# A change to a kernel

A Trainium2 kernel in raw Bass. Each change is traced through the code before it is run; then its result is given, and at the end why.

## The inputs

From the reference program:

~~~python
D_MODEL = 1024
BATCH = 1
SEQ = 1024
DEPTH = 1
MIX_WIDTH = D_MODEL // 2
HG_KEY_DIM = 128
HG_HEADS = MIX_WIDTH // HG_KEY_DIM
HG_VAL_DIM = MIX_WIDTH // HG_HEADS
HG_KEY_WIDTH = HG_HEADS * HG_KEY_DIM
HG_WIDTH = HG_HEADS * HG_VAL_DIM
HG_CHUNK = 64
DIFF_HEAD_DIM = 64
DIFF_HEADS = MIX_WIDTH // (2 * DIFF_HEAD_DIM)
DIFF_QK_WIDTH = DIFF_HEADS * 2 * DIFF_HEAD_DIM
DIFF_V_WIDTH = DIFF_HEADS * 2 * DIFF_HEAD_DIM
Q_BLOCK = 128
IN_WIDTH = 2 * HG_KEY_WIDTH + 2 * HG_WIDTH + 2 * DIFF_QK_WIDTH + 2 * DIFF_V_WIDTH + 2 * D_MODEL
RMS_EPS = 1e-6
kernel_name = "hybrid_hgrn2_diffattn_gated_block"
_drawn_inputs = setup_inputs
def setup_inputs(seed: int = 0) -> dict:
    key = jax.random.key(seed)
    ks = jax.random.split(key, 20)
    f32 = jnp.float32
    n = lambda k, shape, s: jax.random.normal(k, shape, f32) * s
    return {
        "x": n(ks[0], (BATCH, SEQ, D_MODEL), 1.0),
        "c": n(ks[1], (BATCH, D_MODEL), 1.0),
        "w_ada": n(ks[2], (DEPTH, D_MODEL, 3 * D_MODEL), D_MODEL ** -0.5),
        "b_ada": n(ks[3], (DEPTH, 3 * D_MODEL), 0.01),
        "g_pre": 1.0 + n(ks[4], (DEPTH, D_MODEL), 0.02),
        "g_post": 1.0 + n(ks[5], (DEPTH, D_MODEL), 0.02),
        "w_in": n(ks[6], (DEPTH, D_MODEL, IN_WIDTH), D_MODEL ** -0.5),
        "lb_logits": n(ks[7], (DEPTH + 1, HG_KEY_WIDTH), 0.5),
        "hg_norm_gain": 1.0 + n(ks[8], (DEPTH, HG_WIDTH), 0.02),
        "lambda_q1": n(ks[9], (DEPTH, DIFF_HEAD_DIM), 0.1),
        "lambda_k1": n(ks[10], (DEPTH, DIFF_HEAD_DIM), 0.1),
        "lambda_q2": n(ks[11], (DEPTH, DIFF_HEAD_DIM), 0.1),
        "lambda_k2": n(ks[12], (DEPTH, DIFF_HEAD_DIM), 0.1),
        "diff_norm_gain": 1.0 + n(ks[13], (DEPTH, DIFF_V_WIDTH), 0.02),
        "w_branch_a": n(ks[14], (DEPTH, HG_WIDTH, D_MODEL), HG_WIDTH ** -0.5),
        "w_branch_b": n(ks[15], (DEPTH, DIFF_V_WIDTH, D_MODEL), DIFF_V_WIDTH ** -0.5),
        "w_out": n(ks[16], (DEPTH, D_MODEL, D_MODEL), D_MODEL ** -0.5),
    }
def setup_inputs(seed=0):
    import zlib
    import numpy as np
    out = dict(_drawn_inputs(seed))
    spreads = {}
    factors = {'b_ada': 3.826,
     'g_pre': 3.243,
     'g_post': 13.595,
     'hg_norm_gain': 31.342,
     'lambda_q1': 27.691,
     'lambda_k1': 41.558,
     'lambda_k2': 37.352,
     'diff_norm_gain': 38.007,
     'lambda_q2': 8.0}
    for name, (base, spread) in spreads.items():
        noise = np.random.default_rng([zlib.crc32(name.encode()), seed]).standard_normal(out[name].shape)
        drawn = base * np.exp(spread * noise) if base else spread * noise
        out[name] = __import__('jax').numpy.asarray(drawn.astype(out[name].dtype))
    for name, factor in factors.items():
        out[name] = (out[name] * factor).astype(out[name].dtype)
    return out
~~~

## The kernel

This version passes the check below. Parts that the changes do not touch are left out, as marked.

~~~python
from contextlib import ExitStack
import numpy as np
import concourse.bass as bass
from concourse import mybir
ALU = mybir.AluOpType
ACT = mybir.ActivationFunctionType
AX_X = mybir.AxisListType.X
F32 = mybir.dt.float32
F32R = mybir.dt.float32r
I32 = mybir.dt.int32
P = 128
D = 1024
S = 1024
KT = D // P
NT = S // P
HALF = 512
HEADS = 4
MIX = 512
LEVELS = [1, 2, 4, 8, 16, 32, 64]
EPS = 1e-6
LAM_INIT = 0.8 - 0.6 * 1.0
NEG = -1e30
BIG = 2.0 ** 64
DOWN = 2.0 ** -8
UP = 2.0 ** 16
RS = 2.0 ** -12
OVER = P / (RS * 2.0 ** 128)
RS_HALF = 2.0 ** -6
HEAD_KINDS = ["f", "q", "i", "hg", "dq", "dk", "dv", "dg"]
BASE = {"q": 0, "f": 512, "i": 1024, "hg": 1536, "dq": 2048, "dk": 2560, "dv": 3072, "dg": 3584,
        "ma": 4096, "mb": 5120}
SLOTS = 2 * len(HEAD_KINDS)
ROUNDS = HEADS + 2
TILES = ROUNDS * SLOTS // 2
BY_DVE = {"hg", "dq", "dk", "dg"}
def kind_of(j):
    r, k = divmod(j, len(HEAD_KINDS))
    if r < HEADS:
        return HEAD_KINDS[k], BASE[HEAD_KINDS[k]] + P * r
    name = "ma" if r == HEADS else "mb"
    return name, BASE[name] + P * k
def dve_reads(g):
    return sum(kind_of(n // 2)[0] in BY_DVE for n in range(g))
def units(r, s, v):
    out = []
    a = r - 1
    att = 0 <= a < HEADS
    rec = r < HEADS
    if v == 0:
        if att and s < 2:
            out.append(("ssa", a, s))
        if att and 2 <= s <= 9:
            out.append(("pv", a, s - 2))
        if att and 1 <= s <= 8:
            out.append(("tr", a, 2 * (s - 1)))
        if att and s <= 7:
            out.append(("qk", a, s))
        if rec:
            out += {10: [("lev", r, 6)], 11: [("lev", r, 8)], 12: [("vt", r, 1)], 13: [("kt", r, 1)],
                    14: [("dvt", r, 0), ("st", r, 1)], 15: [("o", r, 0)]}.get(s, [])
        if att and s in (11, 12):
            out.append(("ssb", a, s - 11))
    else:
        if att and 5 <= s <= 8:
            out.append(("tr", a, 2 * (s - 1) + 1))
        if rec:
            out += {4: [("lev", r, 0)], 5: [("lev", r, 1)], 6: [("lev", r, 2)], 7: [("lev", r, 3)],
                    8: [("lev", r, 4)], 9: [("lev", r, 5)], 10: [("lev", r, 7)], 11: [("vt", r, 0)],
                    12: [("kt", r, 0)], 13: [("st", r, 0)], 14: [("dvt", r, 1)], 15: [("o", r, 1)]}.get(s, [])
        if r >= HEADS and (r, s) != (HEADS, 0):
            out.append(("br", 0, SLOTS * (r - HEADS) + s - 1))
    return out
def all_units():
    out = [u for r in range(ROUNDS) for s in range(SLOTS) for v in range(2) for u in units(r, s, v)]
    return out + [("br", 0, 2 * SLOTS - 1)]
ORDER = all_units()
AT = {u: n for n, u in enumerate(ORDER)}
BANK_Y = {"ssa": "act", "pv": "act", "vt": "act", "kt": "act", "o": "act", "lev": "dve", "st": "dve", "br": "dve"}
BANK_X = {"tr": "act", "dvt": "act", "ssb": "act"}
ROOTS_A = {(r, s + (r < HEADS)): s - 1 for r in range(1, HEADS + 1) for s in (1, 2)}
O_SPLITS = {(HEADS, 0): [(0, 0), (0, 1), (0, 2)], (HEADS, 1): [(0, 3)], (HEADS, 2): [(0, 4)],
            (HEADS, 10): [(1, 0), (1, 1), (1, 2)], (HEADS, 12): [(1, 3)], (HEADS, 13): [(1, 4)]}
def before(u, names):
    return sum(x[0] in names for x in ORDER[:AT[u]])
def y_act(u):
    return before(u, [k for k, e in BANK_Y.items() if e == "act"])
def y_dve(u):
    return before(u, [k for k, e in BANK_Y.items() if e == "dve"])
def x_act(u):
    return before(u, list(BANK_X))
def build(nc, x, c, w_ada, b_ada, g_pre, g_post, w_in, lb_logits, hg_norm_gain, lambda_q1, lambda_k1,
          lambda_q2, lambda_k2, diff_norm_gain, w_branch_a, w_branch_b, w_out, out):
    ctx = ExitStack()
    with ctx:
        BLOCK = 4096
        START = 16512
        def block_at(name, at, n=1, dt=F32, shape=None):
            return nc.alloc_sbuf_tensor_at(name, shape or [P, n * 1024], dt, offset=START + int(at * BLOCK))
# ... lines 99 to 101 left out
        oa = block_at("oa", 16, 4)
        ob = block_at("ob", 20, 4)
# ... lines 104 to 109 left out
        kt = block_at("kt", 32)
        sc = block_at("sc", 33)
        v_tok = block_at("v_tok", 34)
        st = block_at("st", 35)
        gate_a = block_at("gate_a", 36)
        stage = block_at("stage", 37)
        gate_b = block_at("gate_b", 38)
        Y_AT = [34, 36, 37, 39, 40, 41, 42, 43]
# ... lines 118 to 124 left out
        f2 = block_at("f2", 50, 1, F32, [P, HALF])
# ... lines 126 to 130 left out
        p1 = block_at("p1", 48)
# ... lines 132 to 137 left out
        WO_AT = [38, 48, 49, 26, 27, 28, 29, 47]
# ... lines 139 to 142 left out
        def small(name, n, dt=F32):
            t = nc.alloc_sbuf_tensor_at(name, [P, n], dt, offset=small_at[0])
            small_at[0] += 4 * ((n + 7) // 8 * 8)
            return t
        ident = small("ident", P)
        causal = small("causal", P)
        ones = small("ones", P)
        cols = small("cols", 256)
        used = [0]
        def col(n):
            used[0] += n
            return cols[:, used[0] - n:used[0]]
# ... lines 155 to 158 left out
        gain_a, gain_b = col(HEADS), col(HEADS)
        lb_raw, lb_diff, lb, one_less_lb = col(2 * HEADS), col(HEADS), col(HEADS), col(HEADS)
        ss_x, r_x = col(NT), col(NT)
        f64_, f128_ = col(16), col(8)
# ... lines 163 to 176 left out
        pj = [ctx.enter_context(nc.psum_tensor(f"pj{n}", [P, HALF], F32)) for n in range(2)]
        sp = ctx.enter_context(nc.psum_tensor("sp", [P, 2, 1024], F32))
        bx = ctx.enter_context(nc.psum_tensor("bx", [P, HALF], F32))
        by = ctx.enter_context(nc.psum_tensor("by", [P, HALF], F32))
        def sem(name):
            return ctx.enter_context(nc.semaphore(name))
# ... lines 183 to 201 left out
        s_h = sem("s_h")
# ... lines 203 to 212 left out
        s_unit = {n: sem("s_u_" + n) for n in ("ssa", "pv", "tr", "ssb", "vt", "lev", "kt", "dvt", "st", "o", "br", "qk")}
        s_ya = sem("s_ya")
        s_yd = sem("s_yd")
# ... lines 216 to 220 left out
        s_upd = sem("s_upd")
        s_sqb = sem("s_sqb")
        s_clipa, s_clipb = sem("s_clipa"), sem("s_clipb")
        s_sqa = sem("s_sqa")
        s_rva, s_rvb = sem("s_rva"), sem("s_rvb")
        s_rta, s_rtb = sem("s_rta"), sem("s_rtb")
        s_oah = sem("s_oah")
        s_obh = sem("s_obh")
        s_wb = sem("s_wb")
# ... lines 230 to 260 left out
        def tr_count(tiles):
            h, i = divmod(tiles, NT)
            return 12 * h + i + max(0, i - 4)
        @block.sync
        def _(sp_):
# ... lines 266 to 275 left out
            for dst, src in small_loads:
                sp_.dma_start(dst, src).then_inc(s_small, 16)
            for t in range(NT):
                sp_.dma_start(x_in[:, t * D:(t + 1) * D], x_v[t * P:(t + 1) * P, :]).then_inc(s_xl[t], 16)
            for kt_ in range(KT):
                sp_.dma_start(ada[:, kt_ * 2 * D:(kt_ + 1) * 2 * D],
                              w_ada[0, kt_ * P:(kt_ + 1) * P, 0:2 * D]).then_inc(s_ada[kt_], 16)
            def load_w(j):
                _, base = kind_of(j)
                if j >= 2:
                    sp_.wait_ge(s_wlo, j - 1)
                sp_.dma_start(w_raw[j % 2][:, :].rearrange("p (k n) -> p k n", k=KT),
                              w_in_v[:, :, base:base + P]).then_inc(s_w[j % 2], 16)
            def load_wb(m):
                b, mm = divmod(m, KT)
                if m:
                    sp_.wait_ge(s_wblo, m)
                else:
                    sp_.wait_ge(s_upd, 8 * HEADS)
                    sp_.wait_ge(s_yd, 9 * HEADS)
                src = (w_branch_a if b == 0 else w_branch_b)[0].rearrange("(k p) n -> p k n", p=P)
                sp_.dma_start(wb_raw[:, :].rearrange("p (k n) -> p k n", k=HEADS),
                              src[:, :, mm * P:(mm + 1) * P]).then_inc(s_wb, 16)
            for j in range(TILES):
                load_w(j)
                if j == 1:
                    sp_.wait_ge(s_h, 2 * KT)
                    for kt_ in range(KT):
                        sp_.dma_start(ada_g[:, kt_ * D:(kt_ + 1) * D],
                                      w_ada[0, kt_ * P:(kt_ + 1) * P, 2 * D:3 * D]).then_inc(s_agl, 16)
                r, kk = divmod(j, 8)
                if j >= HEADS * 8:
                    load_wb(j - HEADS * 8)
            for m in range(KT):
                if m == 0:
                    sp_.wait_ge(s_obh, 2 * HEADS)
                if m == 3:
                    sp_.wait_ge(s_proj, ROUNDS * SLOTS)
                if m == 7:
                    sp_.wait_ge(s_unit["br"], 2 * SLOTS)
                sp_.dma_start(wo_raw[m][:, :], w_out[0, m * P:(m + 1) * P, :]).then_inc(s_wo[m], 16)
            for t in range(NT):
                if t == 0:
                    sp_.wait_ge(s_unit["br"], 32)
                if t >= 2:
                    sp_.wait_ge(s_fin, t - 1)
                sp_.dma_start(res[t % 2][:, :], x_v[t * P:(t + 1) * P, :]).then_inc(s_xr[t % 2], 16)
                if t >= 1:
                    sp_.wait_ge(s_fin, t)
                    sp_.dma_start(out_v[(t - 1) * P:t * P, :], y2n[(t - 1) % 2][:, :]).then_inc(s_out[(t - 1) % 2], 16)
            sp_.wait_ge(s_fin, NT)
            sp_.dma_start(out_v[(NT - 1) * P:NT * P, :], y2n[(NT - 1) % 2][:, :]).then_inc(s_out[(NT - 1) % 2], 16)
            for n in range(2):
                sp_.wait_ge(s_out[n], 16 * NT // 2)
        @block.gpsimd
        def _(pool):
            def select(t, view, pattern, base, mult, fill, op=ALU.is_ge):
                pool.affine_select(out=view, in_=view, compare_op=op, fill=fill, base=base,
                                   pattern=pattern, channel_multiplier=mult).then_inc(s_const, 1)
                done[0] += 1
# ... lines 336 to 357 left out
        N_CONST = 10 + 2 + 7 + 7
        @block.tensor
        def _(pe):
            def unit_start(u):
                if u[0] in BANK_X:
                    if x_act(u):
                        pe.wait_ge(s_xa, x_act(u))
                elif u[0] in BANK_Y:
                    if y_act(u):
                        pe.wait_ge(s_ya, y_act(u))
                    if y_dve(u):
                        pe.wait_ge(s_yd, y_dve(u))
            def unit(u):
# ... lines 371 to 417 left out
                elif name == "kt":
                    pe.wait_ge(s_upd, 8 * h + 8)
                    for kk in range(4):
                        cc = 4 * n + kk
                        last = pe.transpose(by[:, kk * P:(kk + 1) * P], k[:, cc * P:(cc + 1) * P], ident[:, :])
                elif name == "st":
                    pe.wait_ge(s_ya, y_act(("kt", h, n)) + 1)
                    for cc in range(4 * n, min(4 * n + 4, NT - 1)):
                        cs = slice(cc * P, (cc + 1) * P)
                        last = pe.matmul(by[:, (cc % 4) * P:(cc % 4 + 1) * P], kt[:, cs], v_tok[:, cs], start=True, stop=True)
                elif name == "o":
                    pe.wait_ge(s_yd, y_dve(("st", h, 1)) + 1)
                    for cc in range(4 * n, 4 * n + 4):
                        cs = slice(cc * P, (cc + 1) * P)
                        dst = by[:, (cc % 4) * P:(cc % 4 + 1) * P]
                        last = pe.matmul(dst, v_tok[:, cs], sc[:, cs], start=True, stop=(cc == 0))
                        if cc > 0:
                            last = pe.matmul(dst, st[:, (cc - 1) * P:cc * P], q[:, cs], start=False, stop=True)
                elif name == "ssa":
                    pe.wait_ge(s_sqa, 2 * h + n + 1)
                    last = pe.matmul(by[:, :], ones[:, :], stage[:, n * HALF:(n + 1) * HALF], start=True, stop=True)
                elif name == "ssb":
                    pe.wait_ge(s_sqb, 2 * h + n + 1)
                    last = pe.matmul(bx[:, :], ones[:, :], p1[:, n * HALF:(n + 1) * HALF], start=True, stop=True)
                elif name == "br":
                    b, mh = divmod(n, SLOTS)
                    half = mh % 2
                    pe.wait_ge(s_olo[b], 4 + half)
                    pe.wait_ge(s_wblo, n // 2 + 1)
                    for h4 in range(HEADS):
# ... lines 448 to 451 left out
                        last = pe.matmul(by[:, :], wl, o_hi[b][:, os_], start=False, stop=(h4 == HEADS - 1))
                last.then_inc(s_unit[name], 1)
            pe.wait_ge(s_const, N_CONST)
            for n in range(2 * KT):
# ... lines 456 to 522 left out
        def _(act):
# ... lines 524 to 539 left out
            for t in range(NT):
                act.activation(x_in[:, t * D:(t + 1) * D], x_in[:, t * D:(t + 1) * D], ACT.Copy,
                               scale=r_x[:, t:t + 1]).then_inc(s_xn, 1)
            for n in range(2 * KT):
                kk, half = n % KT, n // KT
                act.wait_ge(s_xtr, n + 1)
                act.activation(x_t[:, kk * S + half * HALF:kk * S + (half + 1) * HALF],
                               sp[:, (n % 4) // 2, (n % 2) * HALF:(n % 2 + 1) * HALF], ACT.Copy).then_inc(s_xt, 1)
            act.wait_ge(s_lamd, 1)
            act.activation(lam_exp, lam_sum, ACT.Exp).then_inc(s_lame, 1)
            for n in range(2 * KT):
                half, kk = divmod(n, KT)
                act.wait_ge(s_htmp, n + 1)
                act.activation(h_hi[:, kk * S + half * HALF:kk * S + (half + 1) * HALF], h_tmp[n % 2][:, 0:HALF],
                               ACT.Copy).then_inc(s_hhi, 1)
            def evict(g):
                name, _ = kind_of(g // 2)
                r, s = divmod(g, SLOTS)
                src = pj[g % 2]
                ts = slice((g % 2) * HALF, (g % 2 + 1) * HALF)
                act.wait_ge(s_proj, g + 1)
                if name == "f":
                    if r:
                        act.wait_ge(s_unit["st"], 2 * r)
                    act.activation(f[:, ts], src[:, :], ACT.Sigmoid)
                    act.activation(k[:, ts], src[:, :], ACT.Sigmoid, scale=-1.0).then_inc(s_pa, 1)
                elif name == "q":
                    if r:
                        act.wait_ge(s_unit["o"], 2 * r)
                    act.activation(q[:, ts], src[:, :], ACT.Copy).then_inc(s_pa, 1)
                elif name == "i":
                    if r:
                        act.wait_ge(s_oah, 2 * r)
                    act.activation(stage[:, ts], src[:, :], ACT.Copy).then_inc(s_pa, 1)
                elif name == "dv":
                    act.wait_ge(s_unit["vt"], 2 * (r + 1))
                    act.activation(stage[:, ts], src[:, :], ACT.Copy).then_inc(s_pa, 1)
                elif name in ("hg", "dg"):
                    if r:
                        act.wait_ge(s_oah if name == "hg" else s_obh, 2 * r)
                    act.activation((gate_a if name == "hg" else gate_b)[:, ts], src[:, :], ACT.Sigmoid).then_inc(s_pa, 1)
                elif name == "dq":
                    if r:
                        act.wait_ge(s_unit["qk"], 16 * r)
                    else:
                        act.wait_ge(s_agd, KT)
                    for m in range(2):
                        last = act.activation(q_st[m][0:64, ts], src[64 * m:64 * m + 64, :], ACT.Copy)
                    last.then_inc(s_pa, 1)
                elif name == "dk":
                    for m in range(2):
                        act.activation(k_hh[m][0:64, ts], src[64 * m:64 * m + 64, :], ACT.Copy)
                        last = act.activation(k_hh[m][64:P, ts], src[64 * m:64 * m + 64, :], ACT.Copy)
                    last.then_inc(s_pa, 1)
                else:
                    n = g - SLOTS * HEADS
                    if n:
                        act.wait_ge(s_ysum, n)
                    else:
                        act.wait_ge(s_upd, 8 * HEADS)
                    act.activation(sig[:, :], src[:, :], ACT.Sigmoid).then_inc(s_pa, 1)
            def unit(u):
                name, h, n = u
                if name == "qk":
                    i, w = n, (n + 1) * P
                    for m in range(2):
                        no = NT * h + i
                        act.wait_ge(s_max, 2 * no + m + 1)
                        if m == 0 and no >= 2:
                            act.wait_ge(s_unit["tr"], tr_count(no - 1))
                        if m == 1 and i > 0:
                            act.wait_ge(s_comb, no)
                        if m == 1 and i == 0 and h > 0:
                            act.wait_ge(s_obh, 2 * h)
                        dst = p0[i % 2] if m == 0 else p1
                        act.activation(dst[:, 0:w], sp[:, m, 0:w], ACT.Exp, bias=nm[:, 2 * (i % 2) + m:2 * (i % 2) + m + 1],
                                       scale=0.125, accum_out=den[:, 2 * (i % 2) + m:2 * (i % 2) + m + 1]).then_inc(s_exp, 1)
                elif name == "tr":
                    i, half = divmod(n, 2)
                    w = min(4, i + 1 - 4 * half) * P
                    act.wait_ge(s_unit["tr"], before(u, ["tr"]) + 1)
                    if half == 0 and NT * h + i > 0:
                        act.wait_ge(s_unit["pv"], NT * h + i)
                    act.activation(at[:, half * HALF:half * HALF + w], bx[:, 0:w], ACT.Copy).then_inc(s_xa, 1)
                elif name == "pv":
                    act.wait_ge(s_unit["pv"], NT * h + n + 1)
                    act.activation(ob[:, h * S + n * P:h * S + (n + 1) * P], by[:, 0:P], ACT.Copy).then_inc(s_ya, 1)
                elif name == "vt":
                    act.wait_ge(s_unit["vt"], 2 * h + n + 1)
                    act.activation(v_tok[:, n * HALF:(n + 1) * HALF], by[:, :], ACT.Copy).then_inc(s_ya, 1)
                elif name == "dvt":
                    act.wait_ge(s_unit["dvt"], 2 * h + n + 1)
                    act.activation(va_tok[:, n * HALF:(n + 1) * HALF], bx[:, :], ACT.Copy).then_inc(s_xa, 1)
                elif name == "kt":
                    act.wait_ge(s_unit["kt"], 2 * h + n + 1)
                    act.activation(kt[:, n * HALF:(n + 1) * HALF], by[:, :], ACT.Copy).then_inc(s_ya, 1)
                elif name == "o":
                    act.wait_ge(s_unit["o"], 2 * h + n + 1)
                    act.activation(oa[:, h * S + n * HALF:h * S + (n + 1) * HALF], by[:, :], ACT.Copy).then_inc(s_ya, 1)
                    if n == 1:
                        for z in range(2):
                            act.wait_ge(s_clipa, 2 * h + z + 1)
                            zs = slice(z * HALF, (z + 1) * HALF)
                            act.activation(stage[:, zs], stage[:, zs], ACT.Square, scale=DOWN).then_inc(s_sqa, 1)
                elif name == "ssa":
                    act.wait_ge(s_unit["ssa"], 2 * h + n + 1)
                    act.activation(stage[:, n * HALF:(n + 1) * HALF], by[:, :], ACT.Copy).then_inc(s_ya, 1)
                elif name == "ssb":
                    act.wait_ge(s_unit["ssb"], 2 * h + n + 1)
                    act.activation(p1[:, n * HALF:(n + 1) * HALF], bx[:, :], ACT.Copy).then_inc(s_xa, 1)
                elif name == "br" and n >= SLOTS and n % 2 == 1:
                    m = (n - SLOTS) // 2
                    act.wait_ge(s_ysum, n + 1)
                    act.activation(y_hi[m][:, :], y[m][:, :], ACT.Copy).then_inc(s_yhi, 1)
            def root(rv, rt, buf, h, n):
                act.wait_ge(rv, 2 * h + n + 1)
                zs = slice(n * HALF, (n + 1) * HALF)
                act.activation(buf[:, zs], buf[:, zs], ACT.Sqrt).then_inc(rt, 1)
            def wb_high(m):
                act.wait_ge(s_wb, 16 * (m + 1))
                if m:
                    act.wait_ge(s_unit["br"], 2 * m)
                act.activation(wb_hi[:, :], wb_raw[:, :], ACT.Copy).then_inc(s_wbhi, 1)
            def o_high(b, n):
                done = (s_oah, s_obh)[b]
                cut = slice(n * S, (n + 1) * S) if n < 3 else slice(3 * S + (n - 3) * HALF, 3 * S + (n - 2) * HALF)
                act.wait_ge(done, 2 * (n + 1) if n < 3 else 4 + n)
                act.activation(o_hi[b][:, cut], (oa, ob)[b][:, cut], ACT.Copy).then_inc(s_ohi[b], 1)
            for g in range(ROUNDS * SLOTS):
                r, s = divmod(g, SLOTS)
                if g:
                    evict(g - 1)
                for u in units(r, s, 0):
                    unit(u)
                if (r, s) in ROOTS_A:
                    root(s_rva, s_rta, stage, r - 1, ROOTS_A[r, s])
                if 1 <= r <= HEADS and s in (12, 13):
                    root(s_rvb, s_rtb, p1, r - 1, s - 12)
                for b, n in O_SPLITS.get((r, s), []):
                    o_high(b, n)
                if r >= HEADS and s % 2 == 1:
                    wb_high(KT * (r - HEADS) + s // 2)
                for u in units(r, s, 1):
                    unit(u)
                if 1 <= r <= HEADS and s == 9:
                    for z in range(2):
                        act.wait_ge(s_clipb, 2 * (r - 1) + z + 1)
                        zs = slice(z * HALF, (z + 1) * HALF)
                        act.activation(p1[:, zs], p1[:, zs], ACT.Square, scale=DOWN).then_inc(s_sqb, 1)
            evict(ROUNDS * SLOTS - 1)
            unit(("br", 0, 2 * SLOTS - 1))
            for kk in range(KT):
                act.wait_ge(s_wo[kk], 16)
                act.activation(wo_hi[:, kk * D:(kk + 1) * D], wo_raw[kk][:, :], ACT.Copy).then_inc(s_wohi, 1)
            act.wait_ge(s_gb, 1)
            act.activation(gp_row[:, 0:HALF], bx[:, :], ACT.Copy)
            act.activation(gp_row[:, HALF:D], by[:, :], ACT.Copy).then_inc(s_gpr, 1)
            for t in range(NT):
                act.wait_ge(s_y2, t + 1)
                if t:
                    act.wait_ge(s_y2s, t)
                act.activation(sq_o[:, :], sp[:, t % 2, :], ACT.Square, accum_out=ss_o[:, t:t + 1]).then_inc(s_y2s, 1)
                act.wait_ge(s_ro, t + 1)
                act.activation(r_o[:, t:t + 1], r_o[:, t:t + 1], ACT.Sqrt).then_inc(s_rsqo, 1)
        @block.vector
        def _(dve):
            seq = [0]
            def then(ins):
                seq[0] += 1
                ins.then_inc(s_dv, 1)
                dve.wait_ge(s_dv, seq[0])
# ... lines 711 to 741 left out
            def h_part(n):
                half, kk = divmod(n, KT)
                return kk, slice(kk * S + half * HALF, kk * S + (half + 1) * HALF)
            def h_low(n):
                dve.wait_ge(s_hhi, n + 1)
                _, ks = h_part(n)
                dve.tensor_tensor(h_lo[:, ks], h_tmp[n % 2][:, 0:HALF], h_hi[:, ks].bitcast(F32), ALU.subtract).then_inc(s_h, 1)
# ... lines 749 to 763 left out
            def evict(g):
                name, _ = kind_of(g // 2)
                r, s = divmod(g, SLOTS)
                src = pj[g % 2]
                ts = slice((g % 2) * HALF, (g % 2 + 1) * HALF)
                if name == "f":
                    dve.wait_ge(s_pa, g + 1)
                    dve.tensor_scalar(f[:, ts], f[:, ts], one_less_lb[:, r:r + 1], lb[:, r:r + 1], ALU.mult, ALU.add)
                    dve.tensor_scalar(k[:, ts], k[:, ts], one_less_lb[:, r:r + 1], None, ALU.mult).then_inc(s_f, 1)
                elif name in ("hg", "dg"):
                    dve.wait_ge(s_pa, g + 1)
                    gate = gate_a if name == "hg" else gate_b
                    dve.tensor_tensor(gate[:, ts], gate[:, ts], src[:, :], ALU.mult).then_inc(s_pd, 1)
                elif name == "dq":
                    dve.wait_ge(s_pa, g + 1)
                    for m in range(2):
                        last = dve.tensor_tensor(q_st[m][64:P, ts], src[64 * m:64 * m + 64, :],
                                                 q_st[m][0:64, ts].bitcast(F32), ALU.subtract)
                    last.then_inc(s_pd, 1)
                elif name == "dk":
                    dve.wait_ge(s_pa, g + 1)
                    for m in range(2):
                        for half in range(2):
                            hp = slice(64 * half, 64 * half + 64)
                            last = dve.tensor_tensor(k_ll[m][hp, ts], src[64 * m:64 * m + 64, :],
                                                     k_hh[m][0:64, ts].bitcast(F32), ALU.subtract)
                    last.then_inc(s_pd, 1)
            def update(h, g):
                fs = {1: f[:, :], 2: f2[:, :], 4: f[:, 0:256], 8: f[:, 256:384], 16: f[:, 384:448], 32: f[:, 448:480],
                      64: f64_, 128: f128_}
                pairs = fs[g].rearrange("p (b s) -> p b s", s=2)
                dve.tensor_tensor(fs[2 * g], pairs[:, :, 0], pairs[:, :, 1], ALU.mult)
                qv = q[:, :].rearrange("p (b s j) -> p b s j", s=2, j=g)[:, :, 1, :]
                kv = k[:, :].rearrange("p (b s j) -> p b s j", s=2, j=g)[:, :, 0, :]
                shape = [P, 512 // g, g]
                dve.tensor_tensor(qv, qv, pairs[:, :, 0:1].to_broadcast(shape), ALU.mult)
                dve.tensor_tensor(kv, kv, pairs[:, :, 1:2].to_broadcast(shape), ALU.mult).then_inc(s_upd, 1)
            def unit(u):
                name, h, n = u
                if name == "qk":
                    i, w = n, (n + 1) * P
                    for m in range(2):
                        dve.wait_ge(s_unit["qk"], 2 * (NT * h + i) + m + 1)
                        diag = sp[:, m, i * P:(i + 1) * P]
                        then(dve.tensor_tensor(diag, diag, causal[:, :], ALU.add))
# ... lines 809 to 811 left out
                elif name == "lev":
                    dve.wait_ge(s_unit["lev"], 9 * h + n + 1)
                    if n < 2:
                        if n == 0 and h:
                            dve.wait_ge(s_unit["o"], 2 * h)
                        dst = sc[:, n * HALF:(n + 1) * HALF].rearrange("p (c t) -> p c t", c=4)
                        src = by[:, :].rearrange("p (c t) -> p c t", c=4)
                        dve.tensor_tensor(dst, src, ident[:, :].rearrange("p (a t) -> p a t", a=1).to_broadcast([P, 4, P]),
                                          ALU.mult).then_inc(s_yd, 1)
                        if n == 1:
                            dve.wait_ge(s_f, 2 * h + 2)
                            dve.tensor_tensor(q[:, :], q[:, :], f[:, :], ALU.mult).then_inc(s_upd, 1)
                    else:
                        g = LEVELS[n - 2]
                        dve.wait_ge(s_yd, y_dve(u))
                        dst = sc[:, :].rearrange("p (c b s j) -> p c b s j", c=NT, s=2, j=g)[:, :, :, 1, :]
                        mask = masks[n - 2][:, :].bitcast(I32).rearrange("p (a b j) -> p a b j", a=1, j=g)
                        src = by[:, :].rearrange("p (c b j) -> p c b j", c=NT, j=g)
                        dve.copy_predicated(dst, mask.to_broadcast([P, NT, 64 // g, g]), src).then_inc(s_yd, 1)
                        dve.wait_ge(s_upd, 8 * h + n - 1)
                        update(h, g)
                elif name == "st":
                    dve.wait_ge(s_unit["st"], 2 * h + n + 1)
                    if n == 0:
                        dve.wait_ge(s_upd, 8 * h + 8)
                    for cc in range(4 * n, min(4 * n + 4, NT - 1)):
                        dst, src = st[:, cc * P:(cc + 1) * P], by[:, (cc % 4) * P:(cc % 4 + 1) * P]
# ... lines 839 to 842 left out
                                                           in1=src, op0=ALU.mult, op1=ALU.add)
                        then(ins)
                    dve.tensor_copy(t_o, f128_[:, 0:1]).then_inc(s_yd, 1)
                elif name == "o":
                    dve.wait_ge(s_ya, y_act(u) + 1)
                    zs = slice(n * HALF, (n + 1) * HALF)
                    dve.tensor_scalar(stage[:, zs], oa[:, h * S + n * HALF:h * S + (n + 1) * HALF], BIG, -BIG,
                                      ALU.min, ALU.max).then_inc(s_clipa, 1)
                elif name in ("ssa", "ssb"):
                    buf = stage if name == "ssa" else p1
                    if name == "ssa":
                        dve.wait_ge(s_ya, y_act(u) + 1)
                    else:
                        dve.wait_ge(s_xa, x_act(u) + 1)
                    zs = slice(n * HALF, (n + 1) * HALF)
                    then(dve.tensor_scalar(buf[:, zs], buf[:, zs], UP * RS / P, EPS * RS, ALU.mult, ALU.add))
                    then(dve.reciprocal(buf[:, zs], buf[:, zs]))
                    dve.scalar_tensor_tensor(out=buf[:, zs], in0=buf[:, zs], scalar=OVER, in1=buf[:, zs], op0=ALU.is_gt,
                                             op1=ALU.mult).then_inc(s_rva if name == "ssa" else s_rvb, 1)
                elif name == "br":
                    m, half = divmod(n % SLOTS, 2)
                    dve.wait_ge(s_unit["br"], n + 1)
                    dve.wait_ge(s_pa, SLOTS * HEADS + n + 1)
                    ys = y[m][:, half * HALF:(half + 1) * HALF]
                    if n < SLOTS:
                        dve.tensor_tensor(ys, by[:, :], sig[:, :], ALU.mult).then_inc(s_yd, 1)
                        dve.wait_ge(s_yd, y_dve(u) + 1)
                        dve.tensor_copy(t_o, sig[:, 0:1]).then_inc(s_ysum, 1)
                    else:
                        dve.tensor_tensor(sig[:, :], by[:, :], sig[:, :], ALU.mult).then_inc(s_yd, 1)
                        dve.wait_ge(s_yd, y_dve(u) + 1)
                        dve.tensor_tensor(ys, ys, sig[:, :], ALU.add).then_inc(s_ysum, 1)
            def y_low(m):
                dve.wait_ge(s_yhi, m + 1)
                dve.tensor_tensor(y_lo[m][:, :], y[m][:, :], y_hi[m][:, :].bitcast(F32),
                                  ALU.subtract).then_inc(s_ylo, 1)
            def wb_low(m):
                dve.wait_ge(s_wbhi, m + 1)
                dve.tensor_tensor(wb_lo[:, :], wb_raw[:, :], wb_hi[:, :].bitcast(F32), ALU.subtract).then_inc(s_wblo, 1)
            def o_low(b, n):
                cut = slice(n * S, (n + 1) * S) if n < 3 else slice(3 * S + (n - 3) * HALF, 3 * S + (n - 2) * HALF)
                dve.wait_ge(s_ohi[b], n + 1)
                dve.tensor_tensor(o_lo[b][:, cut], (oa, ob)[b][:, cut], o_hi[b][:, cut].bitcast(F32),
                                  ALU.subtract).then_inc(s_olo[b], 1)
            def combine(h, i):
                w, pair = (i + 1) * P, 2 * (i % 2)
                dve.wait_ge(s_exp, 2 * (NT * h + i) + 2)
                then(dve.reciprocal(rden[:, 0:2], den[:, pair:pair + 2]))
                then(dve.tensor_tensor(c1, rden[:, 1:2], neg_lam, ALU.mult))
                then(dve.tensor_scalar(p1[:, 0:w], p1[:, 0:w], c1, None, ALU.mult))
                dve.scalar_tensor_tensor(out=p0[i % 2][:, 0:w], in0=p0[i % 2][:, 0:w], scalar=rden[:, 0:1], in1=p1[:, 0:w],
                                         op0=ALU.mult, op1=ALU.add).then_inc(s_comb, 1)
            def finish(rt, o, gain, gate, h, n, done):
                dve.wait_ge(rt, 2 * h + n + 1)
                buf = stage if o is oa else p1
                zs = slice(n * HALF, (n + 1) * HALF)
                os_ = o[:, h * S + n * HALF:h * S + (n + 1) * HALF]
                then(dve.tensor_tensor(os_, os_, buf[:, zs], ALU.mult))
                dve.scalar_tensor_tensor(out=os_, in0=os_, scalar=gain[:, h:h + 1], in1=gate[:, zs],
                                         op0=ALU.mult, op1=ALU.mult).then_inc(done, 1)
            for g in range(ROUNDS * SLOTS):
                r, s = divmod(g, SLOTS)
                a = r - 1
                if g:
                    evict(g - 1)
                late = [u for u in units(r, s, 0) if u[0] == "ssa" and r < HEADS]
                for u in units(r, s, 0):
                    if u not in late:
                        unit(u)
                if r == 0 and s == 4:
                    dve.wait_ge(s_agl, 16 * KT)
                    for kk in range(KT):
                        row = ada_g[:, kk * D:(kk + 1) * D]
                        if kk == 0:
                            dve.tensor_scalar(acc_g[:, :], row, c_silu[:, 0:1], None, ALU.mult).then_inc(s_agd, 1)
                        else:
                            dve.wait_ge(s_agd, kk)
                            dve.scalar_tensor_tensor(out=acc_g[:, :], in0=row, scalar=c_silu[:, kk:kk + 1], in1=acc_g[:, :],
                                                     op0=ALU.mult, op1=ALU.add).then_inc(s_agd, 1)
                if r == 0 and s == 10:
                    dve.wait_ge(s_gps, 1)
                    then(dve.tensor_tensor(gate_col, bx[:, 0:KT], b_gate, ALU.add))
                    dve.tensor_tensor(gate_col, gate_col, post_col, ALU.mult).then_inc(s_gp, 1)
                if (r, s) in ROOTS_A:
                    finish(s_rta, oa, gain_a, gate_a, a, ROOTS_A[r, s], s_oah)
                if 1 <= r <= HEADS and s in (12, 13):
                    finish(s_rtb, ob, gain_b, gate_b, a, s - 12, s_obh)
                for b, n in O_SPLITS.get((r, s), []):
                    o_low(b, n)
                if r >= HEADS and s % 2 == 1:
                    wb_low(KT * (r - HEADS) + s // 2)
                if r == HEADS + 1 and s >= 3 and s % 2 == 1:
                    y_low((s - 3) // 2)
                for u in units(r, s, 1):
                    unit(u)
                if 1 <= r <= HEADS and s <= 7:
                    combine(a, s)
                for u in late:
                    unit(u)
                if 1 <= r <= HEADS and s == 9:
                    dve.wait_ge(s_ya, y_act(("pv", a, 7)) + 1)
                    for z in range(2):
                        dve.tensor_scalar(p1[:, z * HALF:(z + 1) * HALF], ob[:, a * S + z * HALF:a * S + (z + 1) * HALF],
                                          BIG, -BIG, ALU.min, ALU.max).then_inc(s_clipb, 1)
            unit(("br", 0, 2 * SLOTS - 1))
            y_low(KT - 1)
# ... lines 949 to 967 left out
_INS = ["x", "c", "w_ada", "b_ada", "g_pre", "g_post", "w_in", "lb_logits", "hg_norm_gain", "lambda_q1", "lambda_k1",
        "lambda_q2", "lambda_k2", "diff_norm_gain", "w_branch_a", "w_branch_b", "w_out"]
def kernel(**inputs):
# ... lines 971 to 974 left out
    for name in _INS:
        a = np.ascontiguousarray(inputs[name])
        arrays[f"in_{name}"] = a
        args.append(nc.dram_tensor(f"in_{name}", a.shape, mybir.dt.from_np(a.dtype), kind="ExternalInput").ap())
    out = nc.dram_tensor("out_x", inputs["x"].shape, F32, kind="ExternalOutput").ap()
# ... lines 980 to 983 left out
~~~

## The check

Each version is built for the chip and then run in the instruction-level simulator with its race detector on. The run must end, and the outputs must be finite and agree with the reference within bounds. A version can fail by a data race, a semaphore race, a deadlock, NaN or inf, wrong values, a read of memory that it has not written, or a refusal by the build. The simulator fills memory that was never written with NaN and refuses most reads of bytes that still belong to an earlier tile.

## Change 1, to the kernel above

~~~diff
--- before.py
+++ after.py
@@ -47,8 +47,6 @@
     att = 0 <= a < HEADS
     rec = r < HEADS
     if v == 0:
-        if att and s < 2:
-            out.append(("ssa", a, s))
         if att and 2 <= s <= 9:
             out.append(("pv", a, s - 2))
         if att and 1 <= s <= 8:
@@ -56,8 +54,8 @@
         if att and s <= 7:
             out.append(("qk", a, s))
         if rec:
-            out += {10: [("lev", r, 6)], 11: [("lev", r, 8)], 12: [("vt", r, 1)], 13: [("kt", r, 1)],
-                    14: [("dvt", r, 0), ("st", r, 1)], 15: [("o", r, 0)]}.get(s, [])
+            out += {8: [("lev", r, 4)], 9: [("lev", r, 6)], 10: [("lev", r, 8)], 11: [("vt", r, 1)], 12: [("kt", r, 1)],
+                    13: [("st", r, 1)], 14: [("dvt", r, 0), ("o", r, 1)], 15: [("ssa", r, 1)]}.get(s, [])
         if att and s in (11, 12):
             out.append(("ssb", a, s - 11))
     else:
@@ -65,8 +63,8 @@
             out.append(("tr", a, 2 * (s - 1) + 1))
         if rec:
             out += {4: [("lev", r, 0)], 5: [("lev", r, 1)], 6: [("lev", r, 2)], 7: [("lev", r, 3)],
-                    8: [("lev", r, 4)], 9: [("lev", r, 5)], 10: [("lev", r, 7)], 11: [("vt", r, 0)],
-                    12: [("kt", r, 0)], 13: [("st", r, 0)], 14: [("dvt", r, 1)], 15: [("o", r, 1)]}.get(s, [])
+                    8: [("lev", r, 5)], 9: [("lev", r, 7)], 10: [("vt", r, 0)], 11: [("kt", r, 0)],
+                    12: [("st", r, 0)], 13: [("o", r, 0)], 14: [("dvt", r, 1), ("ssa", r, 0)]}.get(s, [])
         if r >= HEADS and (r, s) != (HEADS, 0):
             out.append(("br", 0, SLOTS * (r - HEADS) + s - 1))
     return out
@@ -77,9 +75,8 @@
 AT = {u: n for n, u in enumerate(ORDER)}
 BANK_Y = {"ssa": "act", "pv": "act", "vt": "act", "kt": "act", "o": "act", "lev": "dve", "st": "dve", "br": "dve"}
 BANK_X = {"tr": "act", "dvt": "act", "ssb": "act"}
-ROOTS_A = {(r, s + (r < HEADS)): s - 1 for r in range(1, HEADS + 1) for s in (1, 2)}
-O_SPLITS = {(HEADS, 0): [(0, 0), (0, 1), (0, 2)], (HEADS, 1): [(0, 3)], (HEADS, 2): [(0, 4)],
-            (HEADS, 10): [(1, 0), (1, 1), (1, 2)], (HEADS, 12): [(1, 3)], (HEADS, 13): [(1, 4)]}
+O_SPLITS = {(HEADS, 0): [(0, 0), (0, 1), (0, 2), (0, 3), (0, 4)],
+            (HEADS, 13): [(1, 0)], (HEADS, 14): [(1, 1), (1, 3)], (HEADS, 15): [(1, 2), (1, 4)]}
 def before(u, names):
     return sum(x[0] in names for x in ORDER[:AT[u]])
 def y_act(u):
@@ -291,16 +288,16 @@
                 if m:
                     sp_.wait_ge(s_wblo, m)
                 else:
-                    sp_.wait_ge(s_upd, 8 * HEADS)
-                    sp_.wait_ge(s_yd, 9 * HEADS)
+                    sp_.wait_ge(s_yd, y_dve(("st", HEADS - 1, 0)))
                 src = (w_branch_a if b == 0 else w_branch_b)[0].rearrange("(k p) n -> p k n", p=P)
                 sp_.dma_start(wb_raw[:, :].rearrange("p (k n) -> p k n", k=HEADS),
                               src[:, :, mm * P:(mm + 1) * P]).then_inc(s_wb, 16)
             for j in range(TILES):
                 load_w(j)
-                if j == 1:
-                    sp_.wait_ge(s_h, 2 * KT)
-                    for kt_ in range(KT):
+                if 1 <= j <= 3:
+                    if j == 1:
+                        sp_.wait_ge(s_h, 2 * KT)
+                    for kt_ in range(3 * (j - 1), min(3 * j, KT)):
                         sp_.dma_start(ada_g[:, kt_ * D:(kt_ + 1) * D],
                                       w_ada[0, kt_ * P:(kt_ + 1) * P, 2 * D:3 * D]).then_inc(s_agl, 16)
                 r, kk = divmod(j, 8)
@@ -435,7 +432,7 @@
                             last = pe.matmul(dst, st[:, (cc - 1) * P:cc * P], q[:, cs], start=False, stop=True)
                 elif name == "ssa":
                     pe.wait_ge(s_sqa, 2 * h + n + 1)
-                    last = pe.matmul(by[:, :], ones[:, :], stage[:, n * HALF:(n + 1) * HALF], start=True, stop=True)
+                    last = pe.matmul(by[:, :], ones[:, :], k[:, n * HALF:(n + 1) * HALF], start=True, stop=True)
                 elif name == "ssb":
                     pe.wait_ge(s_sqb, 2 * h + n + 1)
                     last = pe.matmul(bx[:, :], ones[:, :], p1[:, n * HALF:(n + 1) * HALF], start=True, stop=True)
@@ -561,6 +558,7 @@
                 if name == "f":
                     if r:
                         act.wait_ge(s_unit["st"], 2 * r)
+                        act.wait_ge(s_oah, 2 * r)
                     act.activation(f[:, ts], src[:, :], ACT.Sigmoid)
                     act.activation(k[:, ts], src[:, :], ACT.Sigmoid, scale=-1.0).then_inc(s_pa, 1)
                 elif name == "q":
@@ -569,7 +567,7 @@
                     act.activation(q[:, ts], src[:, :], ACT.Copy).then_inc(s_pa, 1)
                 elif name == "i":
                     if r:
-                        act.wait_ge(s_oah, 2 * r)
+                        act.wait_ge(s_unit["dvt"], 2 * r)
                     act.activation(stage[:, ts], src[:, :], ACT.Copy).then_inc(s_pa, 1)
                 elif name == "dv":
                     act.wait_ge(s_unit["vt"], 2 * (r + 1))
@@ -636,14 +634,12 @@
                 elif name == "o":
                     act.wait_ge(s_unit["o"], 2 * h + n + 1)
                     act.activation(oa[:, h * S + n * HALF:h * S + (n + 1) * HALF], by[:, :], ACT.Copy).then_inc(s_ya, 1)
-                    if n == 1:
-                        for z in range(2):
-                            act.wait_ge(s_clipa, 2 * h + z + 1)
-                            zs = slice(z * HALF, (z + 1) * HALF)
-                            act.activation(stage[:, zs], stage[:, zs], ACT.Square, scale=DOWN).then_inc(s_sqa, 1)
+                    act.wait_ge(s_clipa, 2 * h + n + 1)
+                    zs = slice(n * HALF, (n + 1) * HALF)
+                    act.activation(k[:, zs], k[:, zs], ACT.Square, scale=DOWN).then_inc(s_sqa, 1)
                 elif name == "ssa":
                     act.wait_ge(s_unit["ssa"], 2 * h + n + 1)
-                    act.activation(stage[:, n * HALF:(n + 1) * HALF], by[:, :], ACT.Copy).then_inc(s_ya, 1)
+                    act.activation(k[:, n * HALF:(n + 1) * HALF], by[:, :], ACT.Copy).then_inc(s_ya, 1)
                 elif name == "ssb":
                     act.wait_ge(s_unit["ssb"], 2 * h + n + 1)
                     act.activation(p1[:, n * HALF:(n + 1) * HALF], bx[:, :], ACT.Copy).then_inc(s_xa, 1)
@@ -669,18 +665,19 @@
                 r, s = divmod(g, SLOTS)
                 if g:
                     evict(g - 1)
+                if r >= HEADS and s % 2 == 1:
+                    wb_high(KT * (r - HEADS) + s // 2)
                 for u in units(r, s, 0):
                     unit(u)
-                if (r, s) in ROOTS_A:
-                    root(s_rva, s_rta, stage, r - 1, ROOTS_A[r, s])
+                for u in units(r, s, 1):
+                    unit(u)
+                if r < HEADS and s == 15:
+                    root(s_rva, s_rta, k, r, 0)
+                    root(s_rva, s_rta, k, r, 1)
                 if 1 <= r <= HEADS and s in (12, 13):
                     root(s_rvb, s_rtb, p1, r - 1, s - 12)
                 for b, n in O_SPLITS.get((r, s), []):
                     o_high(b, n)
-                if r >= HEADS and s % 2 == 1:
-                    wb_high(KT * (r - HEADS) + s // 2)
-                for u in units(r, s, 1):
-                    unit(u)
                 if 1 <= r <= HEADS and s == 9:
                     for z in range(2):
                         act.wait_ge(s_clipb, 2 * (r - 1) + z + 1)
@@ -788,16 +785,18 @@
                             last = dve.tensor_tensor(k_ll[m][hp, ts], src[64 * m:64 * m + 64, :],
                                                      k_hh[m][0:64, ts].bitcast(F32), ALU.subtract)
                     last.then_inc(s_pd, 1)
+            fs = {1: f[:, :], 2: f2[:, :], 4: f[:, 0:256], 8: f[:, 256:384], 16: f[:, 384:448], 32: f[:, 448:480],
+                  64: f64_, 128: f128_}
             def update(h, g):
-                fs = {1: f[:, :], 2: f2[:, :], 4: f[:, 0:256], 8: f[:, 256:384], 16: f[:, 384:448], 32: f[:, 448:480],
-                      64: f64_, 128: f128_}
                 pairs = fs[g].rearrange("p (b s) -> p b s", s=2)
-                dve.tensor_tensor(fs[2 * g], pairs[:, :, 0], pairs[:, :, 1], ALU.mult)
                 qv = q[:, :].rearrange("p (b s j) -> p b s j", s=2, j=g)[:, :, 1, :]
                 kv = k[:, :].rearrange("p (b s j) -> p b s j", s=2, j=g)[:, :, 0, :]
                 shape = [P, 512 // g, g]
                 dve.tensor_tensor(qv, qv, pairs[:, :, 0:1].to_broadcast(shape), ALU.mult)
                 dve.tensor_tensor(kv, kv, pairs[:, :, 1:2].to_broadcast(shape), ALU.mult).then_inc(s_upd, 1)
+            def products(g):
+                pairs = fs[g].rearrange("p (b s) -> p b s", s=2)
+                then(dve.tensor_tensor(fs[2 * g], pairs[:, :, 0], pairs[:, :, 1], ALU.mult))
             def unit(u):
                 name, h, n = u
                 if name == "qk":
@@ -823,13 +822,14 @@
                             dve.tensor_tensor(q[:, :], q[:, :], f[:, :], ALU.mult).then_inc(s_upd, 1)
                     else:
                         g = LEVELS[n - 2]
+                        dve.wait_ge(s_upd, 8 * h + n - 1)
+                        update(h, g)
                         dve.wait_ge(s_yd, y_dve(u))
                         dst = sc[:, :].rearrange("p (c b s j) -> p c b s j", c=NT, s=2, j=g)[:, :, :, 1, :]
                         mask = masks[n - 2][:, :].bitcast(I32).rearrange("p (a b j) -> p a b j", a=1, j=g)
                         src = by[:, :].rearrange("p (c b j) -> p c b j", c=NT, j=g)
                         dve.copy_predicated(dst, mask.to_broadcast([P, NT, 64 // g, g]), src).then_inc(s_yd, 1)
-                        dve.wait_ge(s_upd, 8 * h + n - 1)
-                        update(h, g)
+                        products(g)
                 elif name == "st":
                     dve.wait_ge(s_unit["st"], 2 * h + n + 1)
                     if n == 0:
@@ -846,10 +846,10 @@
                 elif name == "o":
                     dve.wait_ge(s_ya, y_act(u) + 1)
                     zs = slice(n * HALF, (n + 1) * HALF)
-                    dve.tensor_scalar(stage[:, zs], oa[:, h * S + n * HALF:h * S + (n + 1) * HALF], BIG, -BIG,
+                    dve.tensor_scalar(k[:, zs], oa[:, h * S + n * HALF:h * S + (n + 1) * HALF], BIG, -BIG,
                                       ALU.min, ALU.max).then_inc(s_clipa, 1)
                 elif name in ("ssa", "ssb"):
-                    buf = stage if name == "ssa" else p1
+                    buf = k if name == "ssa" else p1
                     if name == "ssa":
                         dve.wait_ge(s_ya, y_act(u) + 1)
                     else:
@@ -894,7 +894,7 @@
                                          op0=ALU.mult, op1=ALU.add).then_inc(s_comb, 1)
             def finish(rt, o, gain, gate, h, n, done):
                 dve.wait_ge(rt, 2 * h + n + 1)
-                buf = stage if o is oa else p1
+                buf = k if o is oa else p1
                 zs = slice(n * HALF, (n + 1) * HALF)
                 os_ = o[:, h * S + n * HALF:h * S + (n + 1) * HALF]
                 then(dve.tensor_tensor(os_, os_, buf[:, zs], ALU.mult))
@@ -905,11 +905,11 @@
                 a = r - 1
                 if g:
                     evict(g - 1)
-                late = [u for u in units(r, s, 0) if u[0] == "ssa" and r < HEADS]
+                if r >= HEADS and s % 2 == 1:
+                    wb_low(KT * (r - HEADS) + s // 2)
                 for u in units(r, s, 0):
-                    if u not in late:
-                        unit(u)
-                if r == 0 and s == 4:
+                    unit(u)
+                if r == 0 and s == 7:
                     dve.wait_ge(s_agl, 16 * KT)
                     for kk in range(KT):
                         row = ada_g[:, kk * D:(kk + 1) * D]
@@ -923,22 +923,19 @@
                     dve.wait_ge(s_gps, 1)
                     then(dve.tensor_tensor(gate_col, bx[:, 0:KT], b_gate, ALU.add))
                     dve.tensor_tensor(gate_col, gate_col, post_col, ALU.mult).then_inc(s_gp, 1)
-                if (r, s) in ROOTS_A:
-                    finish(s_rta, oa, gain_a, gate_a, a, ROOTS_A[r, s], s_oah)
-                if 1 <= r <= HEADS and s in (12, 13):
-                    finish(s_rtb, ob, gain_b, gate_b, a, s - 12, s_obh)
-                for b, n in O_SPLITS.get((r, s), []):
-                    o_low(b, n)
-                if r >= HEADS and s % 2 == 1:
-                    wb_low(KT * (r - HEADS) + s // 2)
                 if r == HEADS + 1 and s >= 3 and s % 2 == 1:
                     y_low((s - 3) // 2)
                 for u in units(r, s, 1):
                     unit(u)
                 if 1 <= r <= HEADS and s <= 7:
                     combine(a, s)
-                for u in late:
-                    unit(u)
+                if r < HEADS and s == 15:
+                    for z in range(2):
+                        finish(s_rta, oa, gain_a, gate_a, r, z, s_oah)
+                if 1 <= r <= HEADS and s in (12, 13):
+                    finish(s_rtb, ob, gain_b, gate_b, a, s - 12, s_obh)
+                for b, n in O_SPLITS.get((r, s), []):
+                    o_low(b, n)
                 if 1 <= r <= HEADS and s == 9:
                     dve.wait_ge(s_ya, y_act(("pv", a, 7)) + 1)
                     for z in range(2):
~~~

### Trace

1. The hunks in order.
   - `units`: drops `ssa` from the next round. Moves `lev` 4 to 8, `vt`, `kt`, `st`, `o` one or two slots earlier, with `ssa` in slots 14 and 15.
   - `ROOTS_A` goes; `O_SPLITS` changes.
   - SP: `load_wb(0)` waits on `s_yd` alone; the `ada_g` loads are split over j=1..3.
   - PE `ssa` reads `k`, not `stage`.
   - ACT: `f` also waits `s_oah`, `i` waits `dvt`. Unit `o` squares half by half in `k`; `ssa` copies to `k`. `wb_high` moves to the front, roots after the units.
   - DVE: `update` goes ahead of `copy_predicated`, and `products` is split off. Clip, `ssa` and `finish` use `k`; `wb_low` is first; the `ada_g` sum moves from slot 4 to 7; `finish` and `o_low` come last.

2. Unit order for head r. Slots 4 to 7 hold `lev` 0 to 3. Slot 8 has 4 then 5, slot 9 has 6 then 7, slot 10 has `lev` 8 then `vt` 0. Slot 11 has `vt` 1, `kt` 0; slot 12 `kt` 1, `st` 0; slot 13 `st` 1, `o` 0. Slot 14 has `dvt` 0, `o` 1, `dvt` 1, `ssa` 0; slot 15 `ssa` 1. Each kind keeps ascending n, so waits such as `2 * h + n + 1` still name the right increment. `y_act` and `y_dve` are recomputed from `ORDER`, so bank `by` is handed over under the new order.

3. `lev` on DVE. Does updating q and k before the copy disturb a matmul? `dve.wait_ge(s_unit["lev"], 9 * h + n + 1)` comes first, so level n's matmul has read q and k; the copy reads only `by` and masks, and writes `sc`. For n=2, `s_upd` 8h+1 is the q*f product. `products(1)` then fills `f2`, and `then` waits for completion before n=3 uses it. For n=4, `products(4)` reads f[0:256] and writes f[256:384], whose old f values were last read in n=2. For n=8, `update` reads `f64_`, and `products(64)` fills `f128_` before `st`. No product is read early.

4. Can `f` or its products be overwritten too soon? ACT `sig` waits `s_upd` 32, which now precedes `products(64)`. That product touches only `f64_` and `f128_`, columns of `cols`. `products(32)`, the last reader of `f`, is ahead of the 32nd increment and waited by `then`. The gap is harmless.

5. `load_wb(0)`: `y_dve(("st", 3, 0))` = 3*11 + 9 = 42, reached by head 3's `lev` 8 copy. That copy follows `update(64)`, so 42 covers the removed `s_upd` 32 as well as `s_yd` 36. `wb_raw`'s place is not printed, but the old wait allowed the load before `kt` read k and before `o` read q, so it did not lie on them.

6. `k` as scratch. Who still reads k when DVE clips into it? `kt` transposes on PE precede `o`, and PE matmuls complete in program order. DVE waits `s_ya` at `y_act(u) + 1`, from ACT's copy, which waits `s_unit["o"]`. The last DVE write is covered by `s_upd` 8h+8 in `st`. The chain then runs clip, `s_clipa`, Square, `s_sqa`, matmul, `s_unit`, copy, `s_ya`, reciprocal, `s_rva`, Sqrt, `s_rta`, `finish`, `s_oah`. Each link waits 2h+n+1 or the unit count. The next head's k write waits `s_oah` 2r. Closed for both halves.

7. `stage`. ACT `i` of head r now waits `dvt` 2r, the last reader of `dv`. `dv` waits `vt` 2(r+1), as before. No other user of `stage` remains until `y`, whose slot 37 is written at `br` 4, far after `dvt` of head 3. `gate_a` is still guarded by `s_oah`.

8. Do ACT and DVE block each other in slots 13 to 15? ACT `o` 0 waits DVE's clip; DVE reaches it after `st` 1, which needs only earlier ACT copies. DVE's `finish` for p1 at slot 13 comes after its clip, and ACT's root after its Square. Slot 14: ACT `o` 1 gets the clip, then `dvt` 1 and `ssa` 0 follow in the same order on PE. Slot 15: root 0 needs `ssa` 0, root 1 needs `ssa` 1, and DVE issues both before `finish`. No loop.

9. `O_SPLITS` for b=1 runs n = 0, 1, 3, 2, 4, while `o_low` waits `s_ohi[b]` at n+1. At (4,14) `o_low(1,3)` waits for 4, but `o_high(1,3)` is only the third increment; the fourth is `o_high(1,2)` at (4,15). Can ACT get there while DVE stands? ACT `evict(78)` needs `s_proj` 79 and `s_ysum` 14; DVE did `br` 13 in that same step before `o_low`. `wb_high(7)` needs `s_wb` 128, so `s_wblo` 7, from `wb_low(6)` at slot 13, and `br` 14, whose last unit DVE has already waited on. `load_w(39)` needs `s_wlo` 38, an increment neither printed ACT nor DVE loop makes. ACT passes, the count becomes 4, DVE goes on: a delay, not a hang.

10. Is the data right under that order? `o_low(1,3)` runs after four increments, which include n=3. `o_low(1,2)` waits 3 but follows the wait for 4, which is n=2 itself. PE `br` half 0 waits `s_olo[1]` 4, that is n=0, 1, 3, 2: exactly what the first half needs. Half 1 waits 5. For b=0, all five run at (4,0) once `s_oah` is 8; `br` 0 comes at slot 1.

11. `wb_high(m)` at slot 2m+1 waits `br` 2m, whose last unit sits in slot 2m. Moving it ahead of `qk` and `tr` adds no dependency on them. `wb_low` follows on `s_wbhi`.

12. `ada_g`: loads of 3, 3 and 2 rows sum to 128 on `s_agl`, and DVE waits the full 128, as the Trainium skill on DMA requires for data that has landed. `load_w(3)` needs only `s_wlo` 2. `dq`, evicted at slot 9, waits `s_agd` 8. The PE reader of `acc_g` and the aliases of `ada_g` are left out; a PE wait on `s_agd` in slots 5 or 6 would block `lev` there, but no printed line shows one.

13. `finish` for b follows the units, and ACT's p1 write for i=0 waits `s_obh` 2h. The `w_out` loads wait `s_obh` 8, so `gate_b` and `p1` are free first.

14. No fault follows from the printed code. The riskiest access is the out-of-order `o_low(1,3)`, closed by DVE having done `br` 13 first, so that ACT can reach `o_high(1,2)`. The unseen PE side of `acc_g` leaves some doubt. The forecast is a pass.

Verdict before the run: it passes the check (chance of passing: 77 in 100).

### Result

The version passed the check.

## Why change 1 passed

A near version failed with a data race:

~~~text
RaceCondition: Single-core race (core 0)
WRITE(wb_raw_132) without proper synchronization with prior op READ(mask6_139) which is DVE instruction #589, but this WRITE is only synchronized with DVE instructions through #588. The current op is SDMA packets on HWDGE queue of SP (qSPDynamicHW) engines 0,1,2,3,4,5,6,7,8,9,10,11,12,13,14,15 (#65 on engine 0).
Prior Instruction I-8018 : DVE CopyPredicated wait:S[s_yd]>=41 out=[dt.float32@sc_64_set+64:[[1024, 128], [128, 8], [1, 64]]] in=[dt.int32@mask6_139_set:[[64, 128], [0, 8], [1, 64]], dt.float32@by_set:[[512, 128], [1, 512]]]  update:S[s_yd]++1
[cut]
~~~

From that version to this one:

~~~diff
--- before.py
+++ after.py
@@ -289,6 +289,5 @@
                     sp_.wait_ge(s_wblo, m)
                 else:
-                    sp_.wait_ge(s_upd, 8 * HEADS)
-                    sp_.wait_ge(s_yd, 9 * HEADS)
+                    sp_.wait_ge(s_yd, y_dve(("st", HEADS - 1, 0)))
                 src = (w_branch_a if b == 0 else w_branch_b)[0].rearrange("(k p) n -> p k n", p=P)
                 sp_.dma_start(wb_raw[:, :].rearrange("p (k n) -> p k n", k=HEADS),
~~~

The delicate place is the first `load_wb`, because the change moves `update(h, g)` ahead of `copy_predicated` in `lev`. The near version kept `sp_.wait_ge(s_upd, 8 * HEADS)` and `sp_.wait_ge(s_yd, 9 * HEADS)`. Its message names the pair: the DMA write to `wb_raw` against the read of `mask6` by DVE #589, so these two share bytes; the DMA is ordered only after #588.

That read is head 3's `lev` 8: it waits `s_yd` 41 and raises it to 42. `s_upd` 32 comes from `update(64)`, now just before the copy (likely #588). `s_yd` 36 is passed earlier. Neither covers the copy.

In the earlier passing kernel the copy stood before `update`, so the increment to 32 came after the mask read on the same engine.

Here the single wait is `y_dve(("st", HEADS - 1, 0))`: 3 heads times 11 (nine `lev`, two `st`) plus nine `lev`, which is 42, the copy's own increment. The rule, from the message and the code: a wait that frees memory must be met only by an increment at or after the last reader of the overwritten bytes, unless another wait or a barrier covers that reader. What the near version would do on a chip is not run.

The trace in hindsight. The forecast was right. Step 5 decided it: it counted 42 and tied it to "head 3's `lev` 8 copy", with 32 and 36 covered as well. It did not see that the mask read was what needed the new wait, since it noted that "`wb_raw`'s place is not printed"; step 14 put the main risk at `o_low(1,3)` instead. One detail of step 1 is false: `lev` 4 does not move to an earlier slot; it stays in slot 8 and goes only from `v` 1 to `v` 0, as step 2's order has it. Step 4 treats `sig` as lying over `f` though its allocation is left out, and step 12 leaves the PE reader of `acc_g` and the aliases of `ada_g` open. The pass settles those doubts for the simulator only.

To carry over. When a change moves an instruction that signals ahead of another reader on the same engine, recheck each wait on that semaphore that frees memory: its count must come from an increment at or after the last reader of those bytes, including buffers that share them, unless another wait, a drain or a barrier covers that reader.
